# A change to a kernel

A Trainium2 kernel in raw Bass. Each change is traced through the code before it is run; then its result is given, and at the end why.

## The inputs

From the reference program:

~~~python
D_MODEL = 1024
BATCH = 1
SEQ = 256
DEPTH = 1
A_HEADS = 8
A_HEAD_DIM = 128
IDX_HEADS = 8
IDX_DIM = 64
TOPK_MAX = 256
Q_BLOCK = 128
REL_BUCKETS = 32
REL_MAX_DIST = 128
B_HEADS = 8
B_HEAD_DIM = D_MODEL // B_HEADS
B_CHUNK = 64
C_HEADS = 4
C_QK_DIM = 256
C_V_DIM = 512
C_CHUNK = 128
N_GROUPS = 4
EXPERTS_PER_GROUP = 8
N_EXPERTS = N_GROUPS * EXPERTS_PER_GROUP
EXPERT_TOPK = 2
D_EXPERT = 512
EPS = 1e-6
A_WIDTH = A_HEADS * A_HEAD_DIM
B_WIDTH = B_HEADS * B_HEAD_DIM
C_QK_WIDTH = C_HEADS * C_QK_DIM
C_V_WIDTH = C_HEADS * C_V_DIM
IN_SPLITS = (A_WIDTH, A_WIDTH, A_WIDTH, IDX_HEADS * IDX_DIM, IDX_DIM, IDX_HEADS,
             B_WIDTH, B_WIDTH, B_WIDTH, B_WIDTH,
             C_QK_WIDTH, C_QK_WIDTH, C_V_WIDTH, C_V_WIDTH,
             D_MODEL, D_MODEL, D_MODEL)
N_IN = sum(IN_SPLITS)
DEPTH_2 = 2
N_A = DEPTH_2 // 2
N_B = DEPTH_2 - N_A
D_FF = ((8 * D_MODEL // 3 + 127) // 128) * 128
FFN_RES_SCALE = 0.5
D_A = 2 * D_MODEL
CHUNK = 128
SGU_GROUPS = 8
def setup_inputs(seed=0):
    out = dict(first_inputs(seed))
    for name, value in second_inputs(seed + 1).items():
        if name != "x":
            out[name + "_2"] = value
    return out
def setup_inputs(seed=0):
    import zlib
    import numpy as np
    out = dict(_drawn_inputs(seed))
    spreads = {}
    factors = {'norm2_g': 2.765,
     'hgrn_norm_g': 4.145,
     'router_group_b': 64.0,
     'router_expert_b': 8.0,
     'ffn_norm_2': 3.866,
     'mix_norm_2': 3.916,
     'a_ln_g_2': 33.074,
     'a_ln_b_2': 32.238,
     'a_b_s_2': 4.81,
     'kv_norm_2': 20.349,
     'final_norm_2': 8.328}
    for name, (base, spread) in spreads.items():
        noise = np.random.default_rng([zlib.crc32(name.encode()), seed]).standard_normal(out[name].shape)
        drawn = base * np.exp(spread * noise) if base else spread * noise
        out[name] = jnp.asarray(drawn.astype(out[name].dtype))
    for name, factor in factors.items():
        out[name] = (out[name] * factor).astype(out[name].dtype)
    return out
~~~

## The kernel

This version passes the check below. Parts that the changes do not touch are left out, as marked.

~~~python
from contextlib import ExitStack
import numpy as np
import concourse.bass as bass
from concourse import mybir
F32 = mybir.dt.float32
F32R = mybir.dt.float32r
U32 = mybir.dt.uint32
I32 = mybir.dt.int32
ALU = mybir.AluOpType
ACT = mybir.ActivationFunctionType
AX = mybir.AxisListType.X
NR = 5
# ... lines 13 to 41 left out
    def wait_ge(self, *key):
        if key not in self.at:
            assert self.dry, key
            return
        s, v = self.at[key]
        if self.past.get(id(s), 0) < v:
            self.past[id(s)] = v
            self.e.wait_ge(s.sem, v)
# ... lines 50 to 67 left out
        self.succ, self.final, self.raw, self.after = None, None, None, None
# ... lines 69 to 81 left out
        self.after = None
# ... lines 83 to 94 left out
def build(nc, a, out, scr):
    with ExitStack() as ctx:
# ... lines 97 to 105 left out
        def then_inc(ins, name, *keys, by=1):
            name = prefix[0] + name
            if name not in signals:
                signals[name] = Signal(ctx.enter_context(nc.semaphore(name)))
            s = signals[name]
            s.n += by
            for k in keys:
                at[k] = (s, s.n)
            ins.then_inc(s.sem, by)
# ... lines 115 to 357 left out
        eps, cs, cols, g1, g2 = tiny(4), tiny(8), tiny(32), tiny(8), tiny(8)
# ... lines 359 to 365 left out
        ss1, ssr, sse, sq4 = tiny(2), tiny(2), tiny(2), tiny(4)
# ... lines 367 to 372 left out
        n1j, n1D, n1F, n1G = mem(25248, 1024), mem(32288, 256), v256(mem(33312, 2048)), mem(32544, 512)
# ... lines 374 to 433 left out
        class Norm:
            def __init__(self, name, gain, src, ready, oT=35360, row=None):
                self.name, self.gain, self.src, self.ready = name, gain, src, ready
                self.sq, self.ss, self.half = tiny(4), tiny(2), tiny(2)
# ... lines 438 to 509 left out
        def tensor(e, w):
# ... lines 511 to 589 left out
            def turn_pair(key, src, c, D=None, at="s"):
                b = take(at, *key)
                for i in range(4):
                    v = src[:, i % 2, (c + i // 2) * 128:(c + i // 2 + 1) * 128]
                    o = b[:, 128 * i:128 * i + 128]
                    if D is None:
                        ins = e.transpose(o, v, K(C_ID))
                    else:
                        w.wait_ge(("f2" if key[0] == "kv" else key[0]) + "D", i % 2)
                        ins = e.matmul(o, v, D[:, 128 * (i % 2):128 * (i % 2) + 128], start=True, stop=True)
                full(ins, *key)
            def turn_x(name, src, ready, chunks=8, D=None):
                for key in ready:
                    w.wait_ge(*key)
                for c in range(0, chunks, 2):
                    turn_pair((name, c // 2), src, c, D)
# ... lines 606 to 634 left out
            def shift_columns(c4):
                b = take(7, "shc", c4)
                w.wait_ge("eps")
# ... lines 638 to 815 left out
            def slow_turn(name, src, key, chunks):
                w.wait_ge(*key)
                for c in range(0, chunks, 2):
                    turn_pair((name, c // 2), src, c)
                    yield
                yield
            def warm(n, b=None):
                for _ in range(n):
                    e.matmul(bank[where_is["wo", 0, 1] if b is None else b][:, 0:128], K(C_ID), K(C_ONE), start=True, stop=True)
            def fill(lo, hi):
                for j in range(lo, hi):
                    e.matmul(bank[4 + j // 4][:, 128 * (j % 4):128 * (j % 4) + 128], K(C_ID), K(C_ONE), start=True, stop=True)
# ... lines 828 to 864 left out
            def w_out():
# ... lines 866 to 877 left out
                for p in walk("wo"):
# ... lines 879 to 904 left out
                    warm(3)
                    router(1, lg, (1,))
                    warm(10)
            def route():
# ... lines 909 to 916 left out
                warm(3)
# ... lines 918 to 946 left out
            def down(q, s, b):
                for i in range(2):
# ... lines 949 to 956 left out
                    if (q, s, i) == (NQ - 1, 5, 0):
                        warm(8, 4)
# ... lines 959 to 975 left out
            def experts():
                for q in range(NQ):
# ... lines 978 to 1004 left out
                    if q == NQ - 1:
                        warm(8, 4)
# ... lines 1007 to 1144 left out
            def mix():
                for _ in range(9):
                    yield
                for n in range(10):
# ... lines 1149 to 1157 left out
                    if n >= 2:
                        w.wait_ge("taken", ("mix", n - 2))
                        turn_pair(("sT", n - 2), zu.rearrange("p (t n) -> p t n", t=2), 2 * n - 4)
# ... lines 1161 to 1173 left out
                                    stop=True, skip_group_check=True)
                block(2, 1)
                then_inc(block(2, 2), "stick", ("szm", j))
                for two in (((0, 0), (3, 0)), ((0, 1), (3, 1)), ((0, 2), (3, 2)), ((2, 0), (1, 2))):
                    for h, u in two:
                        block(h, u)
                w.wait_ge("szm", j)
                block(1, 0)
                ins = block(1, 1)
                then_inc(ins, "stick", *[("full", ("sz", j, i)) for i in range(3)])
            def stick():
                def sums(j, first):
                    b = [take(first + i, "sc", j, i) for i in range(3)]
                    sp = sbuf[j][1]
                    for n in range(12):
                        w.wait_ge("ssp", j, n // 6)
                        o = b[n // 4][:, 128 * (n % 4):128 * (n % 4) + 128]
                        ins = e.matmul(o, SLI, sp[:, 128 * n:128 * n + 128], start=True, stop=n % 3 != 1, skip_group_check=True)
                        if n % 3 == 1:
                            ins = e.matmul(o, K(C_ONE), sp[:, 128 * n + 128:128 * n + 256], start=False, stop=True,
                                           skip_group_check=True)
                        if n % 4 == 3:
                            full(ins, "sc", j, n // 4)
                def values(j):
                    b = take(7, "sbo", j)
                    w.wait_ge("sa", j)
                    w.wait_ge("vv", 1)
                    v = [vv[:, 256 * i + 64 * j:256 * i + 64 * j + 64] for i in range(2)]
                    for h in range(4):
                        o, c = slice(64 * (h % 2), 64 * (h % 2) + 64), 256 * (h // 2)
                        l_ = sbuf[j][0][:, 384 * PLACE[h]:384 * PLACE[h] + 384]
                        e.matmul(b[o, c:c + 256], v[0], l_[:, 0:256], start=True, stop=False, skip_group_check=True)
                        ins = e.matmul(b[o, c + 128:c + 256], v[1], l_[:, 256:384], start=False, stop=True,
                                       skip_group_check=True)
                    full(ins, "sbo", j)
                for step in range(15):
                    if step == 0:
                        row(nm[1])
                    if step in (5, 7, 8, 12):
                        j = (5, 7, 8, 12).index(step)
                        sums(j, 4 if j > 1 else 0)
                    if step in (8, 10, 12, 14):
                        values(step // 2 - 4)
                    yield
            def values_in():
                b = take(7, "vv", 0)
                for p in walk("vv"):
                    w.wait_ge(*skey(p, "L"))
                    for i in range(4):
                        k = p.k + i
                        if k == 2:
                            stick_logits(2)
                        w.wait_ge("kv", k // 2)
                        for t in range(2):
                            rows = slice(128 * t, 128 * t + 128)
                            ins = three(b[:, 256 * t:256 * t + 256], (kvT[0][:, k, rows], kvT[1][:, k, rows]),
                                        parts(p, 256 * i, 256), k == 0 and t == 0, k == 7, True)
                    used(ins, p, *([("vv", 0)] if p.end else []))
            def attention_out():
                o = {}
                for p in walk("bo"):
                    w.wait_ge(*skey(p, "L"))
                    for i in range(2):
                        k = p.k + i
                        if p.g == 0 and k == 1:
                            stick_logits(3)
                        if p.g == 1 and k == 7:
                            turn["m"] = 3
                            enter(nf[3], 0)
                        w.wait_ge("osT", k // 2)
                        for t in range(2):
                            if k == 0:
                                o[p.g, t] = take((3, 0, 1, 2)[2 * p.g + t], "bo", p.g, t)
                            rows = slice(128 * t, 128 * t + 128)
                            ins = three(o[p.g, t][:, :], (osT[0][:, k, rows], osT[1][:, k, rows]), parts(p, 512 * i, 512),
                                        k == 0, k == 7)
                    used(ins, p, *([("bo", p.g, t) for t in range(2)] if p.end else []))
            def h_ready(k):
                return ("h", k // 2)
            w.wait_ge("c")
# ... lines 1254 to 1269 stand in the diff
            b = take("m", "rows", 1)
            e.transpose(b[:, 0:128], vv0, K(C_ID))
            full(e.transpose(b[:, 128:145], vv3[0:17, :], K(C_ID)[0:17, 0:17]), "rows", 1)
            warm(5, 3)
            first()
            turn["m"] = 2
            w.wait_ge("consts")
            ticks.spawn(hgrn())
            gemm1("bi", hT, h_ready)
            w.wait_ge("rel_bias")
            b = take((turn["m"] + 1) % 4, "au")
            full(e.matmul(b[0:8, 0:384], aB[0:32, :], aO[0:32, :], start=True, stop=True), "au")
            gemm2("iq", hT, h_ready)
            for p in walk("ik"):
                w.wait_ge(*skey(p, "L"))
                b = take("m", "ik")
                for k in range(8):
                    ins = three(b[0:72, 0:256], parts(p, 72 * k, 72), (hT[0][:, k, :], hT[1][:, k, :]), k == 0, k == 7)
                used(ins, p, ("ik",))
            gemm2("aq", hT, h_ready)
            gemm2("ak", hT, h_ready)
            gemm1("av", hT, h_ready)
            ticks.join()
            ticks.spawn(attention())
            gemm2("cq", hT, h_ready)
            gemm2("ck", hT, h_ready)
            gemm1("cv", hT, h_ready)
            for half in later[0:2]:
                ada(*half)
            gemm1("bg", hT, h_ready)
            for half in later[2:4]:
                ada(*half)
            ticks.join()
            ticks.spawn(retention())
            branch("A", oaT, lambda k: ("oaL", k // 4), 8)
            ticks.join()
            ticks.spawn(slow_turn("obT", ob.rearrange("p (t n) -> p t n", t=2), ("ob2",), 8))
            for g in range(4):
                gemm1(f"cg{g}", hT, h_ready)
                ada(*later[8 + g])
                if g == 3:
                    channels_turned()
            ticks.join()
            ticks.spawn(slow_turn("ocT", oc.rearrange("p (t n) -> p t n", t=2), ("oc2",), 16))
            branch("B", obT, lambda k: ("obT", k // 2), 8)
            ticks.join()
            branch("C", ocT, lambda k: ("ocT", k // 2), 16)
            w_out()
            route()
            experts()
            ffn(0, nm[0])
            def m0_ready(k):
                return ("m0", k // 2)
            def m1_ready(k):
                return ("m1", k // 2)
            gemm1("zv", nm[0].T, m0_ready, {(0, 2): (nm[0], 1)})
            w.wait_ge("ws_in")
            for q in range(2):
                b = take("s", "ws", q)
                for g in range(4):
                    ins = e.transpose(b[:, 128 * g:128 * g + 128], wsr[:, 512 * q + 128 * g:512 * q + 128 * g + 128], K(C_ID))
                full(ins, "ws", q)
            ticks.spawn(mix())
            gemm1("zu", nm[0].T, m0_ready)
            gemm1("so", sT, lambda k: ("sT", k // 2), {(1, 8): (nf[1], 0)})
            ticks.join()
            ffn(1, nf[2])
            turn["m"] = 0
            ffn(2, nm[1])
            for p in walk("kk"):
                w.wait_ge(*skey(p, "L"))
                if p.b:
                    enter(nm[1], 1)
                else:
                    b = take(4, "kk2")
                for k in range(8):
                    w.wait_ge("kv", k // 2)
                    ins = three(b[:, 256 * p.b:256 * p.b + 256], parts(p, 128 * k, 128), (kvT[0][:, k, :], kvT[1][:, k, :]),
                                k == 0, k == 7)
                used(ins, p, *([("kk2",)] if p.end else []))
# ... lines 1350 to 1358 left out
        def scalar(e, w):
            ticks = Ticks()
            split = [0]
            def inc(ins, what, *keys):
                then_inc(ins, "act_" + what, *keys)
# ... lines 1364 to 1404 left out
            def root(ss, n, ep, key):
                w.wait_ge("eps")
                inc(e.activation(ss, ss, ACT.Sqrt, scale=1.0 / n, bias=ep), "root", key)
            def final():
                e.activation(eps[:, 2:3], eps[:, 0:1], ACT.Sqrt)
                for q in range(2):
                    for t in range(2):
# ... lines 1412 to 1415 left out
                        inc(e.activation(fj[:, 0:512], x[:, t, 512 * q:512 * q + 512], ACT.Square, accum_out=sq4[:, c:c + 1]),
                            "sq", ("endsq", c))
                        w.wait_ge("endsq", c)
                        if q:
                            w.wait_ge("endb", t)
                            inc(e.activation(sse[:, t:t + 1], sq4[:, c:c + 1], ACT.Sqrt, scale=1.0 / 1024, bias=sq4[:, c - 1:c]),
                                "root", ("endroot", t))
                        else:
                            w.wait_ge("eps")
                            inc(e.activation(sq4[:, c:c + 1], sq4[:, c:c + 1], ACT.Identity, scale=1.0 / 1024, bias=eps[:, 0:1]),
                                "root", ("endb", t))
# ... lines 1427 to 1493 left out
            def attention():
# ... lines 1495 to 1516 left out
                def head(h):
# ... lines 1518 to 1520 left out
                    for i in range(2):
                        w.wait_ge("amx", h, i)
                        inc(e.activation(ee[i], ee[i], ACT.Exp, bias=mx[:, 2 * h + i:2 * h + i + 1],
                                         accum_out=sm_[:, 2 * h + i:2 * h + i + 1]), "att", ("ae", h, i))
# ... lines 1525 to 1536 left out
            def retention():
                n = 0
                for h in range(4):
                    yield
                    for i in range(2):
# ... lines 1542 to 1548 left out
                        taken(e.activation(cJ, b[:, :], ACT.Square, accum_out=rc[:, 4 * i + h:4 * i + h + 1]), "co", h, i,
# ... lines 1550 to 1553 left out
                root(rc, 512, eps[:, 0:1], ("rcroot",))
# ... lines 1555 to 1559 left out
            def branch(name):
                for i in range(4):
# ... lines 1562 to 1571 left out
                    if name == "C" and i == 3:
                        e.activation(eps[:, 2:3], eps[:, 0:1], ACT.Sqrt)
# ... lines 1574 to 1610 left out
            def experts():
# ... lines 1612 to 1629 left out
                e.activation(eps[:, 3:4], eps[:, 0:1], ACT.Sqrt)
# ... lines 1631 to 1657 left out
            def square(N, t, q, src=None):
                w.wait_ge(*N.ready[q][t])
                if q or t:
                    w.wait_ge(N.name + "sq", 2 * q + t - 1)
                c = 2 * t + q
                inc(e.activation(fj[:, 0:512], N.src[t][:, 512 * q:512 * q + 512], ACT.Square,
                                 accum_out=N.sq[:, c:c + 1]), "sq", (N.name + "sq", 2 * q + t))
            def mean_root(N, ss=None):
                w.wait_ge(N.name + "sum")
                root(N.ss if ss is None else ss, 1024, eps[:, 0:1], (N.name + "root",))
# ... lines 1668 to 1719 left out
                run(f"f{n}o10")
            def ev_z(dst):
                def ev(p):
                    for t in range(2):
                        b = got(p.name, p.g, t)
                        o = 2048 * t + 512 * p.g
                        w.wait_ge("m0rec")
                        taken(e.activation(dst[:, o:o + 512], b[:, :], ACT.Gelu_apprx_tanh, scale=nm[0].ss[:, t:t + 1]), p.name, p.g, t,
                              also=[(p.name, p.g, t)])
                return ev
            def sgu_norm():
                w.wait_ge("bnmv", 1)
                root(mv[:, 1:4:2], 1, eps[:, 1:2], ("lnroot",))
                yield
                for half in range(2):
                    for i in range(2):
                        v = zv[:, 2048 * i + 1024 * half:2048 * i + 1024 * half + 1024]
                        w.wait_ge("nmr")
                        inc(e.activation(v, v, ACT.Identity, scale=mv[:, 2 * i + 1:2 * i + 2], bias=nmr[:, i:i + 1]), "sgu",
                            ("vc", i, half))
                    yield
                for _ in range(9):
                    yield
                for cp in range(8):
                    turned_high("sT", sT, cp)
                    yield
            def stick():
                def shares(j):
                    l_, t_, z_ = sbuf[j]
                    w.wait_ge("szz", j, 2)
                    inc(e.activation(l_, z_, ACT.Abs), "sb", ("sbt", j))
                    w.wait_ge("sbt", j)
                    inc(e.activation(l_, l_, ACT.Exp, scale=-1.0), "sb", ("sbe", j))
                def logarithm(j):
                    l_ = sbuf[j][0]
                    w.wait_ge("sbe", j)
                    inc(e.activation(l_, l_, ACT.Ln, bias=1.0), "sb", ("sbl", j))
                def weights(j):
                    l_, t_, z_ = sbuf[j]
                    w.wait_ge("szc", j, 2)
                    inc(e.activation(l_, z_, ACT.Exp), "sb", ("sa", j))
                def out_high(j):
                    b = got("sbo", j)
                    inc(e.activation(osT[0].rearrange("p c n -> p (c n)")[:, 512 * j:512 * j + 512], b[:, :], ACT.Copy), "sb",
                        ("osH", j))
                for step in range(16):
                    if step == 0:
                        w.wait_ge("kk2")
                        for i in range(2):
                            then_inc(e.dma_start(kk_of[1 - i][i], kk_of[i][i]), "dup_in", ("kkd",), by=16)
                    if step in (3, 5):
                        shares(step // 2 - 1)
                    if step == 4:
                        logarithm(0)
                    if step == 6:
                        logarithm(1)
                        shares(2)
                    if step == 7:
                        logarithm(2)
                        weights(0)
                    if step == 9:
                        out_high(0)
                        weights(1)
                        weights(2)
                    if step == 10:
                        shares(3)
                        out_high(1)
                        logarithm(3)
                    if step == 13:
                        out_high(2)
                        weights(3)
                    if step == 15:
                        out_high(3)
                    yield
            then_inc(e.dma_start(KC[:, 0:256], a["consts"][:, 0:256]), "id_in", ("ident",), by=16)
            o = 0
            for ap, n in ((a["ada_b"][0], 48), (a["norm1_g"][0], 8)):
                then_inc(e.dma_start(vv0[o:o + n, :], ap.rearrange("(r n) -> r n", n=128)), "rows_in0", ("rows", 0), by=16)
                o += n
            b = got("c")
# ... lines 1800 to 1805 stand in the diff
                o += n
            then_inc(e.dma_start(vv3[0:8, :], a["a_b_s_2"][0]), "rows_in1", by=16)
# ... lines 1808 to 1822 stand in the diff
                      also=[("hr", cp)])
            def h_high(cp):
                w.wait_ge("g1", cp)
                w.wait_ge("hr", cp)
                for c in (2 * cp, 2 * cp + 1):
                    inc(e.activation(hT[0][:, c, :], n1F[:, c, :], ACT.Identity, scale=g1[:, c:c + 1], bias=cols[:, c:c + 1]),
                        "turn", ("hH", cp))
            first = [p.j for p in G["first"]]
            def shift_copy(c4):
                b = got("shr", c4)
# ... lines 1833 to 1844 stand in the diff
                shift_copy(c4)
                ahead_to(first[3 * c4] + 1)
                h_high(c4)
            w.wait_ge("lb0")
            inc(e.activation(lb, lbz, ACT.Exp), "lb", ("lb1",))
            run("first", lambda p: (ev_bf if p.name == "bf" else ev_bq)(p))
            w.wait_ge("consts")
            ticks.spawn(hgrn())
            run("bi", copier(bi, 1024))
            run("iq", copier(iq))
            for p in walk("ik"):
                b = got("ik")
                inc(e.activation(ik[0:64], b[0:64, 0:256], ACT.Copy), "ik", ("ik",))
                taken(e.activation(iwT, b[64:72, 0:256], ACT.Copy), "ik", also=[("iwT",)])
                w.wait_ge("ik")
                then_inc(e.dma_start(ik[64:128], ik[0:64]), "dup_in", ("ik2",), by=16)
            run("aq", copier(aq, scale=float(128) ** -0.5))
            run("ak", copier(ak))
            run("av", copier(av, 1024))
            ticks.join()
            ticks.spawn(attention())
            for n, p in enumerate(walk("cq")):
                if n == 0:
                    w.wait_ge("ob", 1, 1)
                    inc(e.activation(obj, ob, ACT.Square), "ob", ("obj",))
                if n == 3:
                    w.wait_ge("obss")
                    root(ssb, 128, eps[:, 0:1], ("obroot",))
            run("ck")
            run("cv", copier(cv, 2048))
            for half in later[0:2]:
                run(("ada", *half))
            def ev_bg(p):
                for t in range(2):
                    b = got("bg", p.g, t)
                    n = 2 * p.g + t
                    if n:
                        w.wait_ge("ob2n", n - 1)
                    taken(e.activation(bgs, b[:, :], ACT.Silu), "bg", p.g, t, also=[("bgs", n)])
            run("bg", ev_bg)
            for half in later[2:4]:
                run(("ada", *half))
            ticks.join()
            ticks.spawn(retention())
            split_high("oa", oaT, oa, ("oa", 7))
            branch("A")
            ticks.join()
            ticks.spawn(slow_turn("obT", obT, 8, lambda c: V2[:, 16:17]))
            for g in range(4):
                def ev_cg(p):
                    for t in range(2):
                        b = got(p.name, 0, t)
                        n = 2 * g + t
                        if n:
                            w.wait_ge("oc2n", n - 1)
                        taken(e.activation(cgs, b[:, :], ACT.Silu), p.name, 0, t, also=[("cgs", n)])
                run(f"cg{g}", ev_cg)
                run(("ada", *later[8 + g]))
            b = got("colt")
            taken(e.activation(colt, b[0:16, 0:128], ACT.Copy), "colt", also=[("colt",)])
            ticks.join()
            ticks.spawn(slow_turn("ocT", ocT, 16))
            branch("B")
            ticks.join()
            branch("C")
            mg_high(3)
            def x_copy(g, t):
                b = got("r", g, t)
                taken(e.activation(rF[g][:, :, 128 * t:128 * t + 128], b[:, :].rearrange("p (c n) -> p c n", n=128), ACT.Copy),
                      "r", g, t)
            def x_square(g, t):
                w.wait_ge("x1", t, g)
                if g or t:
                    w.wait_ge("rsq", 2 * g + t - 1)
                c = 2 * t + g
                inc(e.activation(rj, x[:, t, 512 * g:512 * g + 512], ACT.Square, accum_out=ssq[:, c:c + 1]), "sq",
                    ("rsq", 2 * g + t))
            for p in walk("wo"):
                if p.g and p.k == 4:
                    x_square(0, 0)
# ... lines 1925 to 1931 left out
            root(ssr, 1024, eps[:, 0:1], ("rroot",))
# ... lines 1933 to 1941 left out
            def f0_entered(N, part):
# ... lines 1943 to 1949 left out
                for t in range(2):
# ... lines 1951 to 1954 left out
                    inc(e.activation(fj, x[:, t, :], ACT.Square, accum_out=N.half[:, t:t + 1]), "sq", ("f0sq2", t))
                w.wait_ge("f0ss")
                root(N.ss, 1024, eps[:, 0:1], ("f0root2",))
# ... lines 1958 to 1991 left out
            then_inc(e.dma_start(out[0, 128:256, 0:512], y[1][:, 0:512]), "out1", ("out_done", 1), by=16)
# ... lines 1993 to 1995 left out
        def vector(e, w):
# ... lines 1997 to 1999 left out
            def inc(ins, what, *keys):
                then_inc(ins, "dve_" + what, *keys)
# ... lines 2002 to 2065 left out
            def inverses(name, ss):
                for i in range(2):
                    w.wait_ge(name + "root", i)
# ... lines 2069 to 2491 left out
            def factor(N, src=None):
                w.wait_ge(N.name + "sq", 3)
                inc(e.tensor_reduce(N.ss if src is None else src, N.sq.rearrange("p (t q) -> p t q", q=2), AX, ALU.add), "norm",
                    (N.name + "sum",))
                w.wait_ge(N.name + "root")
# ... lines 2497 to 2719 left out
            w.wait_ge("n1root")
            then(e.reciprocal(ss1, ss1))
            w.wait_ge("ident")
            for i in range(2):
                inc(e.tensor_scalar(n1D[:, 128 * i:128 * i + 128], K(C_ID), ss1[:, i:i + 1], None, ALU.mult), "norm",
# ... lines 2725 to 2897 left out
        def gpsimd(e, w):
            ticks = Ticks()
            def inc(ins, what, *keys):
                then_inc(ins, "pool_" + what, *keys)
# ... lines 2902 to 2991 left out
            e.memset(eps[:, 0:1], EPS)
            e.memset(part32, 1.0 / 32)
            inc(e.memset(eps[:, 1:2], LN_EPS), "eps", ("eps",))
# ... lines 2995 to 3027 left out
        def sync(e, w):
            split = [0]
            fetched = set()
            def fetch(ld):
                for before in (ld.prev, ld.also):
                    if before:
                        w.wait_ge(*(before.release or skey(before.final, "L")))
                kind, i = ld.slot
                if kind == "half" and i % 2 == 0:
                    kind, i = "raw", i // 2
                if kind == "pair":
                    kind, i = pair_of[i][0]
                if ld.slot == ("pre", 6):
                    for h in range(2):
                        then_inc(e.dma_start(ld.raw[h], ld.src[:, 1024 * h:1024 * h + 1024]), "ld_pre6", ("ld", ld.n), by=16)
                else:
                    then_inc(e.dma_start(ld.dst(ld.raw), ld.src), f"ld_{kind}{i}", ("ld", ld.n), by=16)
                fetched.add(ld.n)
            def ahead(p):
                while split[0] < reach(p):
                    q = plan[split[0]]
                    split[0] += 1
                    if q.load.final is q and q.load.succ and q.load.succ.n not in fetched:
                        fetch(q.load.succ)
            def run(*names):
                for name in names:
                    for p in G[name]:
                        ahead(p)
            def first(kind, n):
                return next(ld for ld in loads if ld.slot == (kind, n))
            def branch(name):
                for i in range(4):
                    run(f"{name}g{i}")
                    if name == "C" and i == 3:
                        w.wait_ge("taken", ("rbias",))
                        fetch(first("ex", 10))
                        w.wait_ge(*skey(G["Cg3"][-1], "used"))
                        fetch(first("pre", 4))
                        for p in G["Cw3"][:3]:
                            ahead(p)
                        w.wait_ge(*skey(G["Cw3"][1], "used"))
                        fetch(first("pre", 1))
                    run(f"{name}w{i}")
                    if name != "C":
                        run(("ada", *adas[name][i]))
                    if name == "A" and i == 1:
                        router_in()
                    if name == "B" and i == 0:
                        w.wait_ge("colt")
                        then_inc(e.dma_start(scr.ap()[0:2048].rearrange("(r n) -> r n", n=128), colt), "scr_out", ("colq",), by=16)
                    if name == "B" and i == 1:
                        w.wait_ge("colq")
                        then_inc(e.dma_start(colp.rearrange("p (z k) -> p z k", z=2),
                                             scr.ap()[0:2048].rearrange("(z p k) -> p z k", z=2, k=8)), "skew_in", ("colp",),
                                 by=16)
                        w.wait_ge("full", ("ada", 9))
                        fetch(first("ex", 9))
                        w.wait_ge("full", ("ocT", 7))
                        gate_bias(5, gt2)
                    if name == "C" and i < 2:
                        w.wait_ge("full", ("ocT", 7))
                        w.wait_ge(*skey(G["Bw3"][-1], "used"))
                        for slot in ((0, 1), (2, 3))[i]:
                            fetch(first("ex", slot))
                        if i == 0:
                            w.wait_ge("taken", ("cd", 3))
                            fetch(first("ex", 4))
            def gate_bias(kind, gt):
                then_inc(e.dma_start(gt, a["ada_b"][0][kind * 1024:(kind + 1) * 1024].partition_broadcast(128)),
                         f"gt_in{kind}", ("gt_b", kind), by=16)
            def router_in():
                for dst, src in ((rW[:, :, 0:4], a["router_group_w"][0].rearrange("(k p) n -> p k n", p=128)),
                                 (rW[:, :, 4:36], a["router_expert_w"][0].rearrange("(k p) n -> p k n", p=128)),
                                 (rB[:, 0:4], a["router_group_b"][0].partition_broadcast(128)),
                                 (rB[:, 4:36], a["router_expert_b"][0].partition_broadcast(128))):
                    then_inc(e.dma_start(dst, src), "router_in", ("router",), by=16)
            def overflow():
                w.wait_ge("exu", NQ - 2, 3)
                for ex in range(32):
                    for s in range(6):
# ... lines 3108 to 3114 stand in the diff
            then_inc(e.dma_start(KX, a["consts"][:, C_N:]), "consts_in", ("consts",), by=16)
            then_inc(e.dma_start(vp, a["norm2_g"][0].rearrange("(p k) -> p k", k=8)), "vp_in", ("vp",), by=16)
            run("first")
            w.wait_ge("full", ("shc", 3))
            then_inc(e.dma_start(aB[0:32, :], a["rel_bias"]), "rel_in", by=16)
            then_inc(e.dma_start(aO[0:32, :], a["buckets"]), "rel_in", ("rel_bias",), by=16)
            run("bi", "iq", "ik", "aq")
            w.wait_ge("aU")
            then_inc(e.dma_start(scr.ap().rearrange("(h n) -> h n", h=8), aU[0:8, :]), "scr_out", ("scr",), by=16)
            run("ak", "av")
            p = G["cq"][0]
            ahead(p)
            w.wait_ge("scr")
            w.wait_ge("full", ("hgo", 1, 1))
            skew = bass.AP(tensor=scr, offset=0, ap=[[1, 128], [384, 8], [1, 256]])
            then_inc(e.dma_start(aM.rearrange("p (h n) -> p h n", h=8), skew), "skew_in", ("aM",), by=16)
            run("cq", "ck", "cv", *[("ada", *half) for half in later[0:2]])
            run("bg", *[("ada", *half) for half in later[2:4]])
            branch("A")
            for g in range(4):
                run(f"cg{g}", ("ada", *later[8 + g]))
                if g == 0:
                    w.wait_ge(*skey(G["Aw3"][-1], "used"))
                    gate_bias(2, gt1)
            branch("B")
            branch("C")
            ahead(G["wo"][0])
            w.wait_ge(*skey(G["Cw3"][-1], "used"))
            for i in (0, 2):
                fetch(first("pre", i))
            run("wo")
            for pair in (G["wo"][-4:-2], G["wo"][-2:]):
                i = (pair[0].slot + 1) % NH // 2
                assert [(p.slot + 1) % NH for p in pair] == [2 * i, 2 * i + 1]
                w.wait_ge(*skey(pair[1], "used"))
                for kind in (5 + i, 7 + i):
                    fetch(first("ex", kind))
            w.wait_ge("full", ("lg", 1))
            for i in (5, 6, 3):
                fetch(first("pre", i))
            for q in range(NQ):
                for s in range(6):
                    if (q, s) == (NQ - 1, 3):
                        when(e, w, overflow)
                    if (q, s) == (NQ - 1, 5):
                        for ld in XL["set", q, s]:
                            w.wait_ge(*ld.prev.release)
                        for i in range(2):
                            for ld in XL["set", q, s]:
                                o = slice(1024 * i, 1024 * i + 1024)
                                then_inc(e.dma_start(ld.raw[:, o], ld.src[:, o]), f"ld_{'last' if i else ''}{ld.slot[0]}{ld.slot[1]}",
                                         ("ld", ld.n, i), by=16)
                        continue
                    for z in XL["set", q, s]:
                        if z.n not in fetched:
                            fetch(z.whole)
            for ld in loads:
                if ld.slot[0] == "raw" and ld.prev and ld.prev.release and not ld.release:
                    fetch(ld)
            w.wait_ge("exu", NQ - 1, 3)
            then_inc(e.dma_start(fg[0], a["final_norm_g"].partition_broadcast(128)), "fg_in0", ("fg", "xf"), by=16)
            for c in range(12):
                if c < 11:
                    run(f"f0g{c}", f"f0u{c}")
                if c:
                    run(f"f0o{c - 1}")
                if c == 4:
                    w.wait_ge("xf", 1)
                    then_inc(e.dma_start(wsr.rearrange("p (g s) -> p g s", g=8), a["a_w_s_2"][0].rearrange("g t s -> t g s")),
                             "ws_in", ("ws_in",), by=16)
                    then_inc(e.dma_start(lng, a["a_ln_g_2"][0].partition_broadcast(128)), "ln_in", by=16)
                    then_inc(e.dma_start(lnb, a["a_ln_b_2"][0].partition_broadcast(128)), "ln_in", ("ln_in",), by=16)
            run("zv", "zu", "so")
            for n in (1, 2):
                for c in range(12):
                    if c < 11:
                        run(f"f{n}g{c}", f"f{n}u{c}")
                    if c:
                        run(f"f{n}o{c - 1}")
            run("kk", "q0", "q1", "q2", "vv", "q3", "bo")
            w.wait_ge("xb", 1, 1)
            then_inc(e.dma_start(fg[1], a["final_norm_2"].partition_broadcast(128)), "fg_in1", ("fg", "out"), by=16)
# ... lines 3197 to 3202 left out
            then_inc(e.dma_start(out[0, 0:128, :], y[0]), "out0", ("out_done", 0), by=16)
            w.wait_ge("out", 1)
            then_inc(e.dma_start(out[0, 128:256, 512:1024], y[1][:, 512:1024]), "out2", ("out_done", 2), by=16)
# ... lines 3206 to 3262 left out
~~~

## The check

Each version is built for the chip and then run in the instruction-level simulator with its race detector on. The run must end, and the outputs must be finite and agree with the reference within bounds. A version can fail by a data race, a semaphore race, a deadlock, NaN or inf, wrong values, a read of memory that it has not written, or a refusal by the build. The simulator fills memory that was never written with NaN and refuses most reads of bytes that still belong to an earlier tile.

## Change 1, to the kernel above

~~~diff
--- before.py
+++ after.py
@@ -1254,16 +1254,18 @@
             w.wait_ge("ident")
             b = take("m", "c")
             full(e.transpose(b[:, 0:8], vv2[0:8, :], K(C_ID)[0:8, 0:8]), "c")
-            fill(0, 16)
+            fill(0, 12)
             w.wait_ge("rows", 0)
             b = take("m", "rows", 0)
             full(e.transpose(b[:, 0:56], vv0[0:56, :], K(C_ID)[0:56, 0:56]), "rows", 0)
-            warm(9, 3)
+            fill(14, 16)
+            warm(1, 3)
+            turn_pair(("h", 0), x, 0, n1D, 4)
             shift_rows(0, 0)
-            for cp in range(2):
-                turn_pair(("h", cp), x, 2 * cp, n1D, 4 + cp)
+            turn_pair(("h", 1), x, 2, n1D, 5)
+            turn_pair(("h", 2), x, 4, n1D, 4)
             shift_rows(1, 0)
-            turn_pair(("h", 2), x, 4, n1D, 4)
+            fill(12, 14)
             shift_columns(0)
             turn_pair(("h", 3), x, 6, n1D, 5)
             w.wait_ge("rows", 1)
@@ -1800,6 +1802,15 @@
             taken(e.activation(cs, b[:, 0:8], ACT.Silu), "c", also=[("cs",)])
             w.wait_ge("cs")
             inc(e.activation(csW, cs.unsqueeze(2).to_broadcast([128, 8, 32]), ACT.Copy), "sq", ("csW",))
+            w.wait_ge("eps")
+            e.activation(eps[:, 2:3], eps[:, 0:1], ACT.Sqrt)
+            for t in range(2):
+                w.wait_ge("x", t)
+                if t:
+                    w.wait_ge("n1sq", 0)
+                inc(e.activation(n1j, x[:, t, :], ACT.Square, accum_out=ss1[:, t:t + 1]), "sq", ("n1sq", t))
+            w.wait_ge("n1sq", 1)
+            root(ss1, 1024, eps[:, 0:1], ("n1root",))
             for ap, n in ((a["norm2_g"][0], 8), (a["ffn_norm_2"].rearrange("a b n -> (a b n)"), 32),
                           (a["mix_norm_2"].rearrange("a n -> (a n)"), 16), (a["kv_norm_2"], 8), (a["hgrn_lb_raw"][0], 8)):
                 then_inc(e.dma_start(vv0[o:o + n, :], ap.rearrange("(r n) -> r n", n=128)), "rows_in1", by=16)
@@ -1808,15 +1819,6 @@
             then_inc(e.dma_start(vv3[8:9, :], a["hgrn_norm_g"]), "rows_in1", by=16)
             then_inc(e.dma_start(vv3[9:17, :], a["final_norm_g"].rearrange("(r n) -> r n", n=128)), "rows_in1", ("rows", 1),
                      by=16)
-            w.wait_ge("eps")
-            e.activation(eps[:, 2:3], eps[:, 0:1], ACT.Sqrt)
-            w.wait_ge("x")
-            for t in range(2):
-                if t:
-                    w.wait_ge("n1sq", 0)
-                inc(e.activation(n1j, x[:, t, :], ACT.Square, accum_out=ss1[:, t:t + 1]), "sq", ("n1sq", t))
-            w.wait_ge("n1sq", 1)
-            root(ss1, 1024, eps[:, 0:1], ("n1root",))
             def h_raw(cp):
                 b = got("h", cp)
                 taken(e.activation(n1F.rearrange("p c n -> p (c n)")[:, 512 * cp:512 * cp + 512], b[:, :], ACT.Copy), "h", cp,
@@ -1833,12 +1835,11 @@
                 if c4:
                     w.wait_ge("full", ("shc", c4 - 1))
                 taken(e.activation(shR, b[:, :], ACT.Copy), "shr", c4, also=[("shR", c4)])
-            h_raw(0)
-            h_raw(1)
+            for cp in range(3):
+                h_raw(cp)
             shift_copy(0)
             ahead_to(first[0] + 1)
             h_high(0)
-            h_raw(2)
             h_raw(3)
             for c4 in range(1, 4):
                 ahead_to(first[3 * c4 - 1] + 1)
@@ -3108,7 +3109,8 @@
                         fetch(OL[ex, s])
                 w.wait_ge("ov_y")
             then_inc(e.dma_start(vv2[0:8, :], a["c"][0].rearrange("(r n) -> r n", n=128)), "c_in", ("c",), by=16)
-            then_inc(e.dma_start(x, a["x"][0].rearrange("(t p) n -> p t n", p=128)), "x_in", ("x",), by=16)
+            for t in range(2):
+                then_inc(e.dma_start(x[:, t, :], a["x"][0][128 * t:128 * t + 128, :]), f"x_in{t}", ("x", t), by=16)
             for ld in first_loads:
                 fetch(ld)
             then_inc(e.dma_start(KC[:, 256:], a["consts"][:, 256:C_N]), "consts_in", by=16)
~~~

### Trace

1. The diff in order.
   - Tensor: `fill(0, 16)` becomes `fill(0, 12)`, `fill(14, 16)` and `fill(12, 14)`; this touches banks 4 to 7.
   - Tensor: `warm(9, 3)` becomes `warm(1, 3)`, bank 3.
   - Tensor: the `h` pairs 0 to 2 and `shift_rows(0/1, 0)` are reordered. Pairs use banks 4, 5, 4, 5; inputs are `x` and `n1D`.
   - Scalar: the eps wait, the dummy Sqrt, two Squares into `n1j`/`ss1` and `root` move ahead of the `rows_in1` DMAs. The wait on `"x"` becomes `("x", t)`.
   - Scalar: `h_raw(2)` moves ahead of `shift_copy(0)`; it writes `n1F`.
   - Sync: one `x` DMA on `x_in` becomes two, on `x_in0` and `x_in1`.

2. Fill coverage. `bank[4 + j // 4]` with column `128 * (j % 4)`:
   - j = 0..11 gives all of banks 4, 5 and 6.
   - j = 14, 15 gives bank 7, columns 256 to 511.
   - j = 12, 13 gives bank 7, columns 0 to 255.
   
   The union is the same 16 blocks. Each matmul has `start=True`. Two starts in one bank clear flag bits but not data, and nothing accumulates across these blocks.

3. Can the late fill hit a live bank? It does not call `take`, so no wait protects it. In the printed stretch before it, the `h` pairs are in banks 4 and 5, and `c` and `rows` come from the `"m"` turn. Bank 7 is first taken explicitly by `b = take(7, "shc", c4)` in `shift_columns(0)`, which comes after the fill. TensorE writes land in issue order, by the Trainium skill's PSUM page, so shc data overwrites fill data. The bank of `shift_rows` is in omitted lines; were it 7, `fill(12, 14)` would overwrite `shr`. The printed lines do not place it there. `shr` is read by scalar into `shR` before `shift_columns` writes `shc` to 7. This stays a residual uncertainty.

4. `warm(1, 3)` writes bank 3, columns 0 to 127, where `warm(9, 3)` wrote at the same point after `rows 0`. The operands `K(C_ID)` and `K(C_ONE)` are those of the fill that already followed the `ident` wait. Only the count drops, so the bytes and the place in the queue are unchanged.

5. Bank reuse by the pairs.
   - Old: h0→4, h1→5 (`4 + cp`), h2→4, h3→5.
   - New: h0→4, h1→5, h2→4, h3→5.
   
   h2 needs bank 4 released by `h_raw(0)`, and h3 needs bank 5 released by `h_raw(1)`. The order within each bank is identical, and the relative order of `"m"` takes is also unchanged, because the moved pairs name fixed banks.

6. Does the new interleaving deadlock?
   - Tensor: h0, rows(0,0), h1, h2, rows(1,0), fill, columns(0), h3.
   - Scalar: h_raw 0, 1, 2, shift_copy(0), ahead_to, h_high(0), h_raw(3).
   
   h2 waits for h_raw(0), which needs only h0. h_raw(1) needs h1, and h_raw(2) needs h2; all are issued before rows(1,0). shift_copy(0) needs `shr`, full after rows(1,0), whose tensor predecessors are all served. columns(0) waits for shR 0, supplied by shift_copy(0). h_high(0) waits for `g1` 0, presumably derived from shc 0, and `hr` 0. h3 waits for h_raw(1), already past. h_raw(3) follows h_high(0), but h3 does not need h_high(0). No cycle appears here. With the old scalar order, h2 before rows(1,0) would also have been served by h_raw(0).

7. Is h0 ahead of `shift_rows(0, 0)` safe? h0 waits for `("hD", 0)` and `("hD", 1)`. The vector engine makes `n1D` after `w.wait_ge("n1root")`, the reciprocal and `w.wait_ge("ident")`. `n1root` comes from scalar, which needs `c` full, `eps` and both x DMAs. The transpose for `c` is issued before h0, and `rows 0` also stays before h0. A cycle needs the vector engine to wait, before `n1D`, for something `shift_rows(0, 0)` produces or releases. Those vector lines are omitted; the printed ones show no such wait.

8. The scalar block moved up. The removed lines were an eps wait, the dummy Sqrt, the x wait, the n1sq waits, the two Squares and `root`. All return, with x waits inside the loop.
   - t = 0: waits `("x", 0)`, reads `x[:, 0, :]`, writes `n1j` and `ss1[:, 0:1]`, signals n1sq 0.
   - t = 1: waits `("x", 1)` and n1sq 0, then rewrites `n1j`, so the WAW is ordered by semaphore.
   - n1sq 1 then precedes the in-place Sqrt. It is the later count on the same `act_sq` counter, so both accumulator columns are covered.
   
   `act_sq` still receives csW, n1sq 0, n1sq 1 in that order. `eps[:, 0:1]` is written by the pool memset before the signalling memset of `eps[:, 1:2]`; the producer and wait are unchanged. Pool cores are not ordered across partitions between instructions, but each core serves the same partitions of both memsets, by the Trainium skill's GPSIMD page, so its share of the first comes first.

9. Delayed `rows_in1` DMAs. The variable `o` enters as 48 + 8 = 56. The moved block does not assign `o`; its loop variable is `t`, and `root` has its own parameters. Rows added: 8 + 32 + 16 + 8 + 8 = 72, ending at 128. `ap, n` are rebound by the next `for`. The tensor wait on `("rows", 1)` is after h3. Scalar reaches these DMA starts after waiting only on c, eps and the x DMAs, none of which depends on `rows 1`, so the delay cannot block itself. The semaphore total is unchanged.

10. The x DMAs. `x[:, t, :]` is [128, 1024], and the source rows 128t to 128t+127 are [128, 1024]. The old rearrangement `(t p) n -> p t n` gives the same mapping. The halves are disjoint. Each has its own semaphore reaching 16, so completions of one cannot satisfy the other's wait. Sync issues both with no preceding wait except as before.

11. Does anyone still wait for bare `"x"`? `wait_ge` would assert on an absent key in the real pass. The only printed user was the scalar line now removed. Tensor reads of `x` in the h pairs are ordered through x → n1sq → n1root → hD, and both halves precede n1root. Unseen users cannot be decided.

12. `h_raw(2)` moved early. It writes `n1F` flat columns 1024 to 1535, distinct from cp 0 and 1. Its `hr` signal simply comes before shift_copy. `h_high(0)` reads chunks 0 and 1 only, after g1 0 and hr 0. `n1D` occupies 32288 to 32543 and `n1F` starts at 33312, so writing n1F does not damage the D operand that h3 still reads. `n1j` at 25248 to 26271 overlaps neither.

13. Weighing. No printed line shows a fault. The riskiest new access is the untaken `fill(12, 14)` in bank 7 amid live work, closed as far as printed by `take(7, "shc", c4)` being the first explicit use, after it. The new wait order closes without a cycle, and the split x DMA is fully waited. The remaining doubt is in the omitted `shift_rows` bank and vector prologue. The forecast is a pass.

Verdict before the run: it passes the check (chance of passing: 83 in 100).

### Result

The version passed the check. It also gave the right result on a Trainium2 chip.

## Why change 1 passed

A near version read memory that it had not written, or went out of bounds:

~~~text
RuntimeError: Attempt to read data for psum tensor bank7 (id: 8) accessed memory that's partially uninitialized
~~~

From that version to this one:

~~~diff
--- before.py
+++ after.py
@@ -1259,5 +1259,6 @@
             b = take("m", "rows", 0)
             full(e.transpose(b[:, 0:56], vv0[0:56, :], K(C_ID)[0:56, 0:56]), "rows", 0)
-            warm(3, 3)
+            fill(14, 16)
+            warm(1, 3)
             turn_pair(("h", 0), x, 0, n1D, 4)
             shift_rows(0, 0)
~~~

The easiest break was the coverage of bank 7. `fill` writes block j to `bank[4 + j // 4]`, columns from `128 * (j % 4)`. The old `fill(0, 16)` covered banks 4 to 7 entirely. The new version covers the same 16 blocks: `fill(0, 12)` banks 4 to 6, `fill(14, 16)` bank 7 columns 256 to 511, and `fill(12, 14)` bank 7 columns 0 to 255.

The near version has `warm(3, 3)` where this one has `fill(14, 16)` and `warm(1, 3)`. The warm matmuls write only bank 3, columns 0 to 127. Without `fill(14, 16)`, the fills leave columns 256 to 511 of bank 7 unwritten. Its run stopped on a read of "psum tensor bank7" that was "partially uninitialized". The message does not name the reader or the columns; likely an early whole-bank copy reached that unfilled half, but the reading line is not pinned.

The deciding rule is in the check's description and the message: every PSUM byte read must have been written. So `fill` initializes the banks as well as keeping the tensor engine busy. Its upper bank 7 blocks now come before the pairs, and the lower ones before `shift_columns(0)`, whose `take(7, "shc", c4)` uses that bank.

The trace in hindsight. The forecast was right. Step 2 decided it by counting the same 16 blocks. It did not say that a later read depends on them, and step 3 asked only whether a late fill would overwrite live data. Step 4 is false where it says "the place in the queue are unchanged": the warm call now follows `fill(14, 16)` and precedes `turn_pair(("h", 0), x, 0, n1D, 4)`, where it formerly followed the `rows` transpose and preceded `shift_rows(0, 0)`. Step 9 leaves out the waits on `cs` and `n1sq` before the delayed DMA starts; they are on the scalar engine's own earlier instructions, so its conclusion stands. Steps 3, 7 and 11 rested on left-out lines: the bank of `shift_rows`, the vector prologue, and other users of `"x"`. The pass shows none of them fails in the simulator, and the chip run gave the right result.

To carry over. When filler matmuls are split or moved, list the bank and columns each call writes and check that their union still covers every block, and that each block is written before its bank is first read; warm-up matmuls aimed at another bank do not replace them.
